# A change to a kernel

A Trainium2 kernel in raw Bass. Each change is traced through the code before it is run; then its result is given, and at the end why.

## The inputs

From the reference program:

~~~python
D_MODEL = 1024
BATCH = 1
SEQ = 512
DEPTH = 2
BLOCK = 128
A_WIDTH = D_MODEL // 2
A_HEAD_DIM = 64
A_HEADS = A_WIDTH // A_HEAD_DIM
A_KV_HEADS = A_HEADS // 4
WINDOW = 128
B_WIDTH = D_MODEL - A_WIDTH
SSM_GROUP = 16
SSM_GROUPS = B_WIDTH // SSM_GROUP
SSM_STATE = 64
DT_MIN = 0.001
DT_MAX = 0.1
C_WIDTH = D_MODEL
C_HEADS = A_HEADS
C_HEAD_DIM = C_WIDTH // C_HEADS
C_KV_HEADS = C_HEADS // 4
IDX_HEADS = 8
IDX_DIM = 64
TOPK_MAX = 256
NUM_BUCKETS = 32
REL_MAX_DIST = 1024
EPS = 1e-6
NEG_INF = -1e30
EVEN_SPLITS = (A_WIDTH, A_KV_HEADS * A_HEAD_DIM, A_KV_HEADS * A_HEAD_DIM, A_WIDTH, B_WIDTH, B_WIDTH)
ODD_SPLITS = (C_WIDTH, C_KV_HEADS * C_HEAD_DIM, C_KV_HEADS * C_HEAD_DIM, C_WIDTH,
              IDX_HEADS * IDX_DIM, IDX_DIM, IDX_HEADS)
N_EVEN = (DEPTH + 1) // 2
N_ODD = DEPTH // 2
HEAD_DIM = 64
N_HEADS_TOTAL = D_MODEL // HEAD_DIM
N_MEM_HEADS = 4
N_MIX_HEADS = N_HEADS_TOTAL - N_MEM_HEADS
D_MIX = N_MIX_HEADS * HEAD_DIM
MEM_TOKENS = 256
D_FF = 2816
def setup_inputs(seed=0):
    out = dict(first_inputs(seed))
    for name, value in second_inputs(seed + 1).items():
        if name != "x":
            out[name + "_2"] = value
    return out
def setup_inputs(seed=0):
    import zlib
    import numpy as np
    out = dict(_drawn_inputs(seed))
    spreads = {}
    factors = {'norm_g': 3.103,
     'ev_q_norm_g': 8.0,
     'ev_k_norm_g': 8.0,
     'ev_sinks': 4.864,
     'ev_ssm_log_dt': 3.827,
     'ev_ssm_a_re': 200.0,
     'ev_ssm_a_im': 3.757,
     'ev_ssm_b_re': 4.757,
     'ev_ssm_b_im': 4.728,
     'ev_ssm_c_re': 4.676,
     'ev_ssm_c_im': 4.864,
     'ev_glu_b': 8.0,
     'od_q_norm_g': 8.0,
     'od_k_norm_g': 8.0,
     'norm_mem_2': 4.65,
     'conv_b_2': 18.815,
     'norm_ffn_2': 3.645,
     'b_forget_2': 54.024}
    for name, (base, spread) in spreads.items():
        noise = np.random.default_rng([zlib.crc32(name.encode()), seed]).standard_normal(out[name].shape)
        drawn = base * np.exp(spread * noise) if base else spread * noise
        out[name] = __import__('jax').numpy.asarray(drawn.astype(out[name].dtype))
    for name, factor in factors.items():
        out[name] = (out[name] * factor).astype(out[name].dtype)
    return out
~~~

## The kernel

This version passes the check below. Parts that the changes do not touch are left out, as marked.

~~~python
import math
from contextlib import ExitStack
import numpy as np
import concourse.bass as bass
from concourse import mybir
F32 = mybir.dt.float32
F32R = mybir.dt.float32r
BF16 = mybir.dt.bfloat16
I32 = mybir.dt.int32
ALU = mybir.AluOpType
ACT = mybir.ActivationFunctionType
P = 128
S = 512
T = S // P
# ... lines 15 to 50 left out
class Weights:
# ... lines 52 to 59 left out
        self.used = ctx.enter_context(nc.semaphore("w_used"))
# ... lines 61 to 69 left out
    def load(self, sp, until):
        for n in range(self.sent, min(len(self.slots), until + RAW + SPLIT)):
            kk, nn, pieces = self.slots[n]
            if n >= RAW:
                sp.wait_ge(self.split_done, n - RAW + 1)
            dst = self.raw[:, n % RAW, 0:kk * nn].rearrange("p (k n) -> p k n", k=kk)
            for c, src in pieces:
                sp.dma_start(dst[:, :, c:c + src.shape[2]], src).then_inc(self.loaded[n % RAW], 16)
            self.sent = n + 1
# ... lines 79 to 98 left out
def block_kernel(nc, t, out):
    ctx = ExitStack()
    with ctx:
        sb = lambda name, shape, dt=F32: ctx.enter_context(nc.sbuf_tensor(name, shape, dt))
        sig = lambda name: Signal(ctx, nc, name)
        W = Weights(ctx, nc)
        def tiles(w, k0, kk):
            return w[k0 * P:(k0 + kk) * P, :].rearrange("(k p) n -> p k n", p=P)
        def wide(w, c0, width, kd=KD):
            first = len(W.slots)
            for c in range(c0, c0 + width, 256):
                n = min(256, c0 + width - c)
                W.add(kd, n, [(0, tiles(w, 0, kd)[:, :, c:c + n])])
            return first
        def deep(w, k_first, k_tiles):
            first = len(W.slots)
# ... lines 115 to 118 left out
            return first
        ev, od, fox, dil = t["ev_w_in"][0], t["od_w_in"][0], t["w_in_fox_2"][0], t["w_in_dil_2"][0]
        AW, CW, FW = AH * AD, CH * CD, FH * FD
        w_ev_u = wide(ev, AW + 256 + 512, 512)
        w_ev_q = wide(ev, 0, AW)
# ... lines 124 to 144 left out
        def deep_half(w, half, k_first, k_tiles):
            first = len(W.slots)
# ... lines 147 to 149 left out
            return first
# ... lines 151 to 158 left out
        for layer in range(2):
# ... lines 160 to 172 left out
            for part in range(2):
                first = len(W.slots)
# ... lines 175 to 177 left out
                w_up[layer, part] = first
# ... lines 179 to 184 left out
        ident = sb("ident", [P, P])
# ... lines 186 to 190 left out
        ps = ctx.enter_context(nc.psum_tensor("ps", [P, 8, 512], F32))
# ... lines 192 to 201 left out
        sem = lambda name: ctx.enter_context(nc.semaphore(name))
        counts = {}
        def tally(name, total):
            s, base = counts[name] if name in counts else (sem(name), 0)
# ... lines 206 to 209 left out
        def product(pe, o, w, x, start, stop, token_major):
            for i, (a, b) in enumerate(((w[0], x[0]), (w[0], x[1]), (w[1], x[0]))):
# ... lines 212 to 254 left out
        class Seam:
# ... lines 256 to 263 left out
            def turn(self, pe, tile):
                pe.wait_ge(self.scaled.s, self.scaled.at(tile + 1))
                for k in range(KD):
                    mm = pe.transpose(self.bank(k)[:, (tile % 2) * P:(tile % 2) * P + P], self.normed[:, tile % 2, k * P:(k + 1) * P],
                                      ident[:, :])
                    if tile % 2 == 1 and k % 2 == 1:
                        mm.then_inc(self.turned.s, 1)
            def begin(self, pe, slot, banks, half, n=P):
                hi, lo = W.parts(slot)
                for k in range(KD):
                    pe.wait_ge(self.x_ready.s, self.x_ready.at(KD * half + k + 1))
                    for j, bank in enumerate(banks):
# ... lines 276 to 278 left out
            def tensor(self, pe, first, banks, n=P):
# ... lines 280 to 286 left out
                self.begin_both(pe, first, banks, n)
            def begin_all(self, pe, first, banks):
                self.turn(pe, 0)
                self.turn(pe, 1)
                self.begin_both(pe, first, banks)
            def begin_both(self, pe, first, banks, n=P):
                pe.wait_ge(W.split_done, first + 1)
                self.begin(pe, first, banks[0:2], 0)
                self.turn(pe, 2)
                self.turn(pe, 3)
                pe.wait_ge(W.split_done, first + 2)
                self.begin(pe, first + 1, banks[2:], 0, n)
                self.begin(pe, first, banks[0:2], 1).then_inc(W.used, 1)
                self.begin(pe, first + 1, banks[2:], 1, n).then_inc(W.used, 1)
            def preload(self, act):
                linker(act, act_link)(act.activation(seam_stat[:, 0, 0:1], eps_col[:, 0:1], ACT.Sqrt))
            def scalar(self, act):
                link = linker(act, act_link)
                normed = self.normed
                def scaled(tile):
# ... lines 307 to 312 left out
                    link(act.activation(normed[:, tile % 2, :], h[:, tile, :], ACT.Square, accum_out=seam_stat[:, 0, tile:tile + 1]))
# ... lines 314 to 365 left out
        class EvenLayer:
            Q = 4
            C = S // Q
            N = 4 * T
            def __init__(self):
                self.at = at_a
                place = at_a
# ... lines 373 to 383 stand in the diff
                self.tm = place("s_tm", 66, [P, 4, 4, 32])
                self.bb = place("s_bb", 68, [P, 2, S])
                self.ub, self.uc = place("s_ub", 76, [P, 2, 2, 256]), place("s_uc", 80, [P, 2, 2, 256])
                self.cm = place("s_cmul", 84, [P, 2, 256])
                self.R, self.RI = place("s_R", 88, [P, 26, ST]), place("s_RI", 90, [P, ST], I32)
                self.RP = ps[:, 3, 0:26 * ST].rearrange("p (i j) -> p i j", j=ST)
                self.par, self.raw = place("s_par", 90.5, [P, 8, ST]), place("s_raw", 91.25, [P, 3, ST])
                self.tmp = [place(f"s_tmp{i}", kb, [P, S])[:, :] for i, kb in enumerate((76, 78, 74))]
                self.cs = nc.alloc_sbuf_tensor_at("s_cs", [P, 2, 4, S], F32, offset=h_at)
                X = [[place(f"s_X{i}", kb, [P, S])[:, :] for i, kb in pair] for pair in (((0, 12), (1, 88)), ((2, 84), (3, 86)))]
# ... lines 394 to 396 left out
                self.time = place("s_time", 74, [P, self.C])
                self.y_hi, self.y_lo = place("y_hi", 30, [P, 4, S], F32R), place("y_lo", 38, [P, 4, S], F32R)
                self.gb, self.val, self.gat = place("gate_b", 46, [P, 4, S]), place("glu_val", 54, [P, 4, S]), place("glu_gate", 22, [P, 4, S])
                self.window = place("window", 68, [P, AH, 2 * P])
                self.L, self.PT = place("a_L", 76, [P, 4, 2 * P]), place("a_PT", 80, [P, 2, 7 * P])
                self.stat = soft_stat
                self.bucket, self.rel = place("bucket", 0, [NB, BX]), place("rel", 2.5, [NB, AH])
                self.neg, self.brow = place("neg_rows", 2.75, [AH, 2, BX]), place("brow", 7.75, [AH, 2, BX])
                self.ident_in, self.cols_in, self.ssm_in, self.bc_in, self.rel_in, self.sink_in = (
                    sem("a_" + n) for n in ("ident_in", "cols_in", "ssm_in", "bc_in", "rel_in", "sink_in"))
                self.time_in, self.sum_in, self.eps_ready, self.zeroed, self.bias_made, self.brow_ready, self.rows_stored = (
                    sem("a_" + n) for n in ("time_in", "sum_in", "eps_ready", "zeroed", "bias_made", "brow_ready", "rows_stored"))
                self.window_in, self.h_in, self.sin_asked, self.sin_ready, self.b_ready, self.b_spread = (
# ... lines 410 to 417 stand in the diff
                    sem("a_" + n) for n in ("inv_ready", "spread", "spread_free", "scored", "logged", "expd"))
                self.scaled, self.turned, self.copied, self.summed, self.freed, self.glu_summed = (
                    sem("a_" + n) for n in ("scaled", "turned", "copied", "summed", "freed", "glu_summed"))
                self.glu_ready, self.gates_ready, self.joined, self.ga_ready = (
                    sem("a_" + n) for n in ("glu_ready", "gates_ready", "joined", "ga_ready"))
                self.x_in = [sem(f"a_x_in{i}") for i in range(T)]
                self.first = Seam(None, C_NORM_G, (0, 1, 2, 3), self.normed, self.x_in)
                b = []
                for slot in range(2):
# ... lines 427 to 434 stand in the diff
                def operand(k):
                    if k < 4:
                        return self.att_hi[:, k, :], self.att_lo[k][:, :]
                    return x_hi[:, k, :], x_lo[:, k, :]
                self.out = Out(w_ev_out, out_groups, operand, [(0, 1, 2, 3), (4, 5, 6, 7)])
                self.steps = [(pair, qb) for pair in range(4) for qb in range(T)]
                self.gate_first = self.unit(w_ev_gb[0], 0)
                self.gate_fill = {s: (self.gate_first + min(s // 2, 3), 4 * (s % 2)) for s in (0, 1, 2, 3, 4, 5, 14, 15)}
                self.glu_fill = {6 + n: n for n in range(8)}
            def unit(self, slot, j):
                return [(u[0], u[1]) for u in self.units].index((slot, j))
# ... lines 446 to 450 left out
            def sync(self, sp):
                for i in range(2):
                    sp.dma_start(h[:, i, :], t["x"][0][i * P:(i + 1) * P, :]).then_inc(self.x_in[i], 16)
                W.load(sp, -RAW - SPLIT + 1)
                for i in range(2, T):
                    sp.dma_start(h[:, i, :], t["x"][0][i * P:(i + 1) * P, :]).then_inc(self.x_in[i], 16)
                self.load_more(sp)
                W.load(sp, -RAW - SPLIT + 2)
# ... lines 459 to 464 stand in the diff
                sp.wait_ge(self.X_ready, 4)
                sp.wait_ge(self.y_made, 3)
                sp.wait_ge(self.evacuated, self.unit("v", 0) + 1)
                for i in range(T):
                    sp.dma_start(h[:, i, :], t["x"][0][i * P:(i + 1) * P, :]).then_inc(self.h_in, 16)
            def load_tables(self, act):
                for dst, src, arrival in ((self.rel[:, :], "rel_bias", self.rel_in), (self.bucket[:, :], "c_bucket", self.rel_in),
                                          (self.neg[:, :, :], "c_neg_rows", self.rel_in), (ident[:, :], "c_ident", self.ident_in),
# ... lines 473 to 479 left out
            def gpsimd(self, pool):
                pool.memset(self.ca[:, :, :, :], 0.0)
                pool.memset(self.bb[:, :, :], 0.0).then_inc(self.zeroed, 1)
            def tensor(self, pe):
                def dense(m):
                    slot, j, bank = self.units[m]
                    before = [i for i in range(m) if self.units[i][2] == bank]
# ... lines 487 to 497 stand in the diff
                        own_terms(bank)
                        return
                    if slot == "v":
                        pe.wait_ge(self.evacuated, self.unit(w_ev_v, 0) + 1)
                        for tile in range(T):
                            mm = pe.transpose(ps[:, bank, tile * P:(tile + 1) * P], self.vt[:, tile * P:(tile + 1) * P], ident[:, :])
                        mm.then_inc(self.block_done, 1)
                        return
                    if j == 0:
# ... lines 507 to 526 stand in the diff
                        for i in range(2):
                            for b in range(4):
                                c0 = 128 * k + 32 * b
                                mm = pe.matmul(ps[32 * b:32 * b + 32, bank, k * P:(k + 1) * P].rearrange("p (d n) -> p d n", d=4),
                                               self.bb[:, i, c0:c0 + 32], self.ca[:, 0:4, i, c0:c0 + 32], start=i == 0, stop=i == 1)
                    mm.then_inc(self.block_done, 1)
                def outputs(k):
                    y = self.y_bank[k]
                    pe.wait_ge(self.evacuated, self.unit("own", 0) + 1)
# ... lines 536 to 538 left out
                    else:
                        pe.wait_ge(self.y_ready, (1, 3)[k - 2])
                    for d in range(self.Q):
                        for b in range(4):
                            r = slice(32 * b, 32 * b + 32)
                            pe.matmul(ps[r, y, d * P:S], self.tm[r, k, d, :], self.u[r, k, 0:S - d * P], start=d == 0, stop=False,
                                      skip_group_check=True)
                    pe.wait_ge(self.X_ready, k + 1)
                    for s in range(self.Q):
                        for part in range(2):
                            for b in range(4):
                                c0 = 128 * k + 32 * b
                                mm = pe.matmul(ps[32 * b:32 * b + 32, y, s * P + 1:(s + 1) * P], self.ca[:, s + 1, part, c0:c0 + 32],
                                               self.X[k][part][:, b * P:b * P + P - 1], start=False, stop=s == 3 and part == 1,
                                               skip_group_check=True)
                    mm.then_inc(self.y_made, 1)
                def sq_sum(i):
                    pe.wait_ge(self.squared, i + 1)
# ... lines 557 to 568 stand in the diff
                        for e in range(2):
                            c = 12 * tile + 2 * i + e
                            mm = pe.matmul(ps[64 * e:64 * e + 64, 2 + 4 * (i % 2), tile * P:(tile + 1) * P],
                                           self.inv[:, c:c + 1].to_broadcast([P, 64]), ident[:, :], start=True, stop=True)
                    mm.then_inc(self.spread, 1)
# ... lines 574 to 578 left out
                self.first.begin_all(pe, w_ev_u, (4, 5, 6, 7))
# ... lines 580 to 582 left out
                sq_sum(0)
                sq_sum(1)
                for m in range(7, 16):
                    dense(m)
# ... lines 587 to 595 stand in the diff
                    spread(i)
                dense(19)
                dense(20)
                end_states(2)
# ... lines 600 to 618 left out
            def attend(self, pe):
                def scores(s):
                    pair, qb = self.steps[s]
                    k0, k1 = self.keys(qb)
                    if s == 0:
                        pe.wait_ge(self.evacuated, self.gate_first)
                        pe.wait_ge(self.v_free, 4)
                    else:
                        pe.wait_ge(self.logged, 2 * s)
                    for e in range(2):
                        r = slice(64 * e, 64 * e + 64)
                        pe.matmul(ps[:, e, 0:(k1 - k0) * P], self.q[r, pair, qb * P:(qb + 1) * P], self.k[r, pair // 2, k0 * P:k1 * P],
                                  start=True, stop=True).then_inc(self.scored, 1)
                def turn(s):
                    _, qb = self.steps[s]
                    k0, k1 = self.keys(qb)
                    if s == 0:
                        pe.wait_ge(self.y_ready, 2)
                    if s >= 2:
                        pe.wait_ge(self.copied, s - 1)
                    for e in range(2):
                        pe.wait_ge(self.scaled, 2 * s + e + 1)
                        for i in range(k1 - k0):
                            c0 = e * (k1 - k0) * P + i * P
                            mm = pe.transpose(ps[:, 2 + 2 * (s % 2), c0:c0 + P], self.L[:, (2 * s + e) % 4, i * P:(i + 1) * P], ident[:, :])
                    mm.then_inc(self.turned, 1)
                def values(pair):
# ... lines 646 to 649 left out
                    for kb in range(T):
                        n = P if kb == T - 1 else 2 * P
                        for e in range(2):
                            mm = pe.matmul(ps[64 * e:64 * e + 64, 3, kb * P:kb * P + n], self.v[:, kb, kv * AD:(kv + 1) * AD],
                                           self.PT[:, e, 2 * kb * P:2 * kb * P + n], start=kb == 0, stop=kb == T - 1, skip_group_check=True)
                            if kb == T - 1:
                                mm.then_inc(self.summed, 1)
                def gated(n):
                    half, i = divmod(n, 4)
# ... lines 659 to 714 left out
            def scalar(self, act):
# ... lines 716 to 722 left out
                    else:
                        act.wait_ge(self.block_done, self.told(m))
                    act.activation(dst, ps[:, bank, :], func).then_inc(self.evacuated, 1)
                def square(i, x):
# ... lines 727 to 733 stand in the diff
                    link(act.activation(self.cs[:, 0, k, :], self.cs[:, 0, k, :], ACT.Abs))
                    act.activation(self.cs[:, 0, k, :], self.cs[:, 0, k, :], ACT.Sin, scale=-6.283185,
                                   bias=pih_col[:, 0:1]).then_inc(self.table_ready, 1)
                def spread(dst, src, done):
                    for g in range(2):
                        r = slice(64 * g, 64 * g + 64)
# ... lines 740 to 743 left out
                self.first.preload(act)
                act.wait_ge(self.cols_in, 16)
                self.first.scalar(act)
                by_chunk = lambda x: x.rearrange("p (c s) -> p s c", s=self.Q)
                for m in range(4):
                    slot, j, bank = self.units[m]
                    act.wait_ge(W.used, slot + 1)
                    act.activation(self.u[:, m, :].rearrange("p (s c) -> p s c", s=self.Q), by_chunk(ps[:, bank, :]),
# ... lines 752 to 755 left out
                def spread_b(m):
                    act.wait_ge(self.b_ready, m + 1)
                    spread(self.bb if m == 0 else self.ca[:, 5 - m, :, :], self.ub[:, m % 2, :, :], self.b_spread)
                def spread_c(d):
                    act.wait_ge(self.c_ready, d + 1)
                    spread(self.ca[:, d, :, :], self.uc[:, d % 2, :, :], self.c_spread)
                def evacuate_t(j):
                    evacuate(self.unit("t", j), self.bt[:, j // 2, j % 2, :])
# ... lines 764 to 766 left out
                evacuate_q(0)
                square(0, self.q[:, 0, :])
                evacuate_q(1)
                act.wait_ge(self.zeroed, 1)
                spread_b(0)
# ... lines 772 to 784 stand in the diff
                spread_c(0)
                spread_c(1)
                for k in range(1, 4):
                    tables(k)
                slot, j, bank = self.units[16]
# ... lines 790 to 796 left out
                evacuate(17, self.ga[0][:, :])
                spread_c(2)
                act.wait_ge(self.sq_summed, 6)
                act.activation(self.inv[:, :], ps[:, 6, 0:T * 12], ACT.Sqrt, bias=eps_col[:, 0:1]).then_inc(self.root_ready, 1)
                spread_c(3)
                spread_c(4)
                evacuate(18, self.ga[1][:, :])
                evacuate(19, self.tm[:, :, :, :].rearrange("p k d n -> p (k d n)"))
                rows = lambda h0, n: bass.AP(bias_rows, (AH + h0) * BX + 1, [[1, P], [BX, n], [1, 2 * P]])
                act.dma_start(self.window[:, 0:6, :], rows(0, 6)).then_inc(self.window_in, 16)
# ... lines 807 to 823 stand in the diff
                    k0, k1 = self.keys(qb)
                    w = (k1 - k0) * P
                    for e in range(2):
                        hd = 2 * pair + e
                        x, y = self.stat[:, (2 * s + e) % 4, :], self.L[:, (2 * s + e) % 4, 0:w]
# ... lines 829 to 848 left out
                def glu(n):
                    half, i = divmod(n, 4)
# ... lines 851 to 858 left out
                for s in range(self.N):
# ... lines 860 to 866 left out
                    if s == 1:
                        act.wait_ge(self.y_ready, 4)
                        for k in range(4):
                            act.activation(self.u[:, k, :], self.u[:, k, :], ACT.Gelu_apprx_tanh).then_inc(self.gelu_done, 1)
# ... lines 871 to 874 left out
                for i in range(4):
                    act.activation(self.gb[:, i, :], self.gb[:, i, :], ACT.Silu).then_inc(self.gates_ready, 1)
            def vector(self, dve):
# ... lines 878 to 883 left out
                for a, root in enumerate((CD ** 0.5, AD ** 0.5)):
# ... lines 885 to 892 left out
                def exp_parts(z, power, frac, tmp):
# ... lines 894 to 906 left out
                    link(dve.tensor_copy(power, self.RI[:, :].bitcast(F32)))
                self.first.vector(dve)
# ... lines 909 to 954 left out
                a_ = (par[:, 4, :], par[:, 5, :])
                dve.wait_ge(self.bc_in, 32)
                dve.wait_ge(self.evacuated, 4)
                for m in range(4):
                    if m >= 2:
                        dve.wait_ge(self.b_spread, 2 * (m - 1))
                    re, im = (par[:, 2, :], par[:, 3, :]) if m == 0 else a_
# ... lines 962 to 974 left out
                def output_power(d):
                    if d >= 2:
                        dve.wait_ge(self.c_spread, 2 * (d - 1))
                    times(self.uc[:, d % 2, :, :], self.uc[:, (d + 1) % 2, :, :], *a_, -1).then_inc(self.c_ready, 1)
                    dve.wait_ge(self.c_ready, d + 1)
                def chunk_states(k):
                    by_j = lambda x: x.rearrange("p (b c) -> p b c", b=4)
                    if k >= 1:
                        dve.wait_ge(self.X_ready, k)
                    dve.wait_ge(self.v_made, k + 1)
# ... lines 985 to 994 left out
                    dve.tensor_tensor(by_j(t1), re, by_j(sin), ALU.mult).then_inc(self.v_free, 1)
                    dve.wait_ge(self.v_free, k + 1)
# ... lines 997 to 1003 left out
                    if k == 3:
                        dve.wait_ge(self.y_made, 2)
# ... lines 1006 to 1011 left out
                    dve.tensor_tensor(im, im, t2, ALU.add).then_inc(self.X_ready, 1)
                def skip(k):
                    dve.wait_ge(self.y_made, k + 1)
                    dve.scalar_tensor_tensor(self.u[:, k, :], self.u[:, k, :], col[:, C_SKIP + k:C_SKIP + k + 1], ps[:, self.y_bank[k], :],
                                             ALU.mult, ALU.add).then_inc(self.y_ready, 1)
# ... lines 1017 to 1023 left out
                dve.wait_ge(self.b_spread, 8)
# ... lines 1025 to 1028 left out
                dve.reciprocal(self.inv[:, :], self.inv[:, :]).then_inc(self.inv_ready, 1)
# ... lines 1030 to 1039 left out
            def weigh(self, dve):
# ... lines 1041 to 1066 left out
                def finish(pair):
                    dve.wait_ge(self.summed, 2 * (pair + 1))
                    dve.wait_ge(self.ga_ready, pair + 1)
                    g = self.ga[pair][:, :]
# ... lines 1071 to 1073 left out
                by_time = lambda x: x.rearrange("p (c s) -> p s c", s=self.Q)
                by_step = lambda x: x.rearrange("p (s c) -> p s c", s=self.Q)
                def y_split(k, part):
                    if part == 0:
                        dve.wait_ge(self.gelu_done, k + 1)
# ... lines 1079 to 1114 left out
        def at_a(name, kb, shape, dt=F32):
            return nc.alloc_sbuf_tensor_at(name, shape, dt, offset=arena_at + int(kb * KB))
        def at(name, kb, shape, dt=F32):
            return at_a(name, 10 + kb, shape, dt)
        class OddLayer:
# ... lines 1120 to 1129 left out
            def __init__(self, seam, out_):
                place = at_a
                self.seam, self.out = seam, out_
                self.gate, self.far = place("od_gate", 0, [P, 8, S]), place("od_bias", 16, [P, 2, S])
                self.v, self.unseen = place("od_v", 20, [P, T, 2 * CD]), place("unseen", 24, [P, T, S], BF16)
                self.qk = place("od_qk", 28, [P, 10, S])
                self.qi, self.ki = place("qi", 56, [P, 4, S]), place("ki", 64, [P, S])
                self.raw_wi = place("raw_wi", 66, [P, S])
                self.sq, self.inv = place("od_squares", 70, [P, 2, S]), place("od_inverse", 48, [P, S])
                self.seen, self.score = place("seen", 74, [P, 4, S]), place("score", 82, [P, 9 * P])
                self.top, self.wi = place("top", 86.5, [P, 8]), place("wi", 86.75, [P, T, IH])
                self.causal, self.ident_b = place("od_causal", 88, [P, S]), place("od_ident_b", 91, [P, P], BF16)
                self.L, self.PT = place("od_L", 82, [P, 4, S]), place("od_PT", 56, [P, 28 * P])
                self.stat = soft_stat
                self.causal_in, self.far_in = sem("o_causal_in"), [sem("o_far_in0"), sem("o_far_in1")]
                self.block_done, self.evacuated, self.wi_turned, self.wi_ready = (
                    sem("o_" + n) for n in ("block_done", "evacuated", "wi_turned", "wi_ready"))
                self.dotted, self.seen_ready, self.seen_used, self.squared, self.sq_summed = (
                    sem("o_" + n) for n in ("dotted", "seen_ready", "seen_used", "squared", "sq_summed"))
                self.root_ready, self.inv_ready, self.spread, self.spread_free = (
                    sem("o_" + n) for n in ("root_ready", "inv_ready", "spread", "spread_free"))
                self.scored, self.logged, self.expd, self.scaled = (sem("o_" + n) for n in ("scored", "logged", "expd", "scaled"))
                self.turned, self.copied, self.summed, self.freed, self.gated = (
                    sem("o_" + n) for n in ("turned", "copied", "summed", "freed", "gated"))
                self.zeroed = sem("o_zeroed")
# ... lines 1155 to 1157 left out
                for i, (slot, j) in enumerate(rest):
# ... lines 1159 to 1167 left out
                for hd, at_ in enumerate(self.FILL):
# ... lines 1169 to 1174 left out
            def scores_of(self, qb):
                first = (qb - 1) * (qb + 2) // 2
                return self.score[:, first * P:(first + qb + 1) * P]
            def sync(self, sp):
                sp.wait_ge(self.evacuated, 1)
                sp.dma_start(self.causal[:, :], t["c_causal"]).then_inc(self.causal_in, 16)
                W.load(sp, w_od_v)
                for hd in range(CH):
# ... lines 1183 to 1187 left out
                    if hd % 2 == 1:
                        W.load(sp, w_od_gate + hd // 2)
            def tensor(self, pe):
# ... lines 1191 to 1211 left out
                def dots(n):
# ... lines 1213 to 1217 left out
                    for e in range(2):
                        r = slice(64 * e, 64 * e + 64)
                        pe.matmul(ps[:, 4 + 2 * (n % 2) + e, 0:(qb + 1) * P], self.qi[r, i0 // 2, qb * P:(qb + 1) * P],
                                  self.ki[r, 0:(qb + 1) * P], start=True, stop=True).then_inc(self.dotted, 1)
                def sq_sum(i):
                    pe.wait_ge(self.squared, i + 1)
                    if i == 0:
                        pe.wait_ge(self.wi_ready, 1)
                    c0 = 20 - i
                    pe.matmul(ps[0:10, 3, :], head_sum[:, 1, c0:c0 + 10], self.sq[:, i % 2, :], start=i == 0, stop=i == 9).then_inc(self.sq_summed, 1)
                def spread(i):
# ... lines 1229 to 1233 left out
                    pe.matmul(ps[:, 4 + i % 4, :], ident[:, i:i + 1].to_broadcast([P, P]), self.inv[:, :],
                              start=True, stop=True).then_inc(self.spread, 1)
                self.seam.tensor(pe, w_od_qi[0], (4, 5, 6), ID + IH)
                for n in range(24):
                    m = self.ki_unit + 1 + n // 2
                    dense(m, 4 * (n % 2), 4 * (n % 2) + 4)
                    if n == 0:
                        pe.wait_ge(self.evacuated, self.ki_unit + 1)
                        for i in range(T):
                            mm = pe.transpose(ps[:, 3, i * IH:(i + 1) * IH], self.raw_wi[ID:ID + IH, i * P:(i + 1) * P],
                                              ident[ID:ID + IH, ID:ID + IH])
# ... lines 1245 to 1247 left out
                    if n % 2 == 1 and m > self.k_unit:
                        sq_sum(m - self.k_unit - 1)
                dense(self.v_unit)
                sq_sum(9)
# ... lines 1252 to 1263 left out
            def attend(self, pe):
# ... lines 1265 to 1277 left out
                def turn(u):
# ... lines 1279 to 1282 left out
                    for i in range(qb + 1):
                        mm = pe.transpose(ps[:, 4 + u % 2, i * P:(i + 1) * P], self.L[:, u % 4, i * P:(i + 1) * P], ident[:, :])
                    mm.then_inc(self.turned, 1)
                def values(hd):
# ... lines 1287 to 1290 left out
                    for kb in range(T):
                        c0 = (13 * (hd % 2) + 4 * kb) * P
                        mm = pe.matmul(ps[:, 6, kb * P:S], self.v[:, kb, kv * CD:(kv + 1) * CD], self.PT[:, c0:c0 + S - kb * P],
                                       start=kb == 0, stop=kb == T - 1, skip_group_check=True)
# ... lines 1295 to 1326 left out
            def scalar(self, act):
# ... lines 1328 to 1336 left out
                def square(i):
# ... lines 1338 to 1340 left out
                    act.activation(self.sq[:, i % 2, :], self.qk[:, i, :], ACT.Square).then_inc(self.squared, 1)
# ... lines 1342 to 1373 left out
                act.activation(self.inv[0:10, :], ps[0:10, 3, :], ACT.Sqrt, bias=eps_col[0:10, 0:1]).then_inc(self.root_ready, 1)
                evacuate(self.v_unit + 1, self.v[:, 2:4, :].rearrange("p t d -> p (t d)"))
                for i in range(4):
                    evacuate(self.gate_unit + i, self.gate[:, i, :], ACT.Silu)
                self.done, self.evacuate = done, evacuate
                self.soft(act)
            def soft(self, act):
# ... lines 1381 to 1386 left out
                def copy(u):
# ... lines 1388 to 1391 left out
                    c0 = (13 * (hd % 2) + qb) * P
                    act.activation(self.PT[:, c0:c0 + 3 * (qb + 1) * P].rearrange("p (k q) -> p k q", q=3 * P)[:, :, 0:P],
                                   ps[:, 4 + u % 2, 0:(qb + 1) * P].rearrange("p (k q) -> p k q", q=P), ACT.Copy).then_inc(self.copied, 1)
                def silu(i):
                    act.wait_ge(self.evacuated, self.gate_unit + i + 1)
                    act.activation(self.gate[:, i, :], self.gate[:, i, :], ACT.Silu).then_inc(self.gated, 1)
# ... lines 1398 to 1410 left out
            def vector(self, dve):
# ... lines 1412 to 1415 left out
                dve.memset(self.inv[:, :], 0.0).then_inc(self.zeroed, 1)
# ... lines 1417 to 1447 left out
                dve.reciprocal(self.inv[0:10, :], self.inv[0:10, :]).then_inc(self.inv_ready, 1)
# ... lines 1449 to 1499 left out
        causal, causal_in = at_a("causal", 0, [P, S]), sem("causal_in")
# ... lines 1501 to 1503 left out
        class Memory:
            def __init__(self, X, Y, open_):
# ... lines 1506 to 1509 left out
                self.arrived = (sem("mem_in0"), sem("mem_in1"))
                self.rooted, self.inverted, self.scaled = sem("mem_rooted"), sem("mem_inverted"), sem("mem_scaled")
                self.turned, self.hi_ready, self.ready = sem("mem_turned"), sem("mem_hi"), sem("mem_x")
                self.block_done, self.evacuated = sem("mem_block"), sem("mem_evacuated")
# ... lines 1514 to 1584 left out
        class Mixer:
            SEQ = (0, 1, "m0", "m1", 2, 3, 4, 5)
            N = 8 * T
            def __init__(self, layer):
# ... lines 1589 to 1599 left out
                if layer == 0:
# ... lines 1601 to 1604 left out
                    self.tables_in, self.soft_ready, self.cum_ready = sem("forget_in"), sem("forget_soft"), sem("cum_ready")
                else:
                    self.tmp, self.mask = at("rope_tmp", 44, [P, 2, S]), at("dilated_mask", 72, [P, S])
                    self.cos, self.sin, self.swap = at("rope_cos", 74, [P, S]), at("rope_sin", 76, [P, S]), at("rope_swap", 78, [P, P])
                    self.tables_in, self.swapped, self.swap_free, self.roped = (sem(n) for n in ("rope_in", "swapped", "swap_free", "roped"))
# ... lines 1610 to 1708 left out
            def tensor(self, pe):
# ... lines 1710 to 1718 left out
                def scores(s):
                    i, p, qb = self.steps[s]
                    if qb == 0:
# ... lines 1722 to 1727 left out
                        else:
                            place = [(id(d), tile) for d, tile, _ in self.rope_tiles].index((id(self.k), p))
                            pe.wait_ge(self.roped, place + 1)
# ... lines 1731 to 1924 left out
        class ConvFFN:
# ... lines 1926 to 1980 left out
            def scalar(self, act):
# ... lines 1982 to 1989 left out
                def gate_silu(u):
                    act.wait_ge(self.conv_done.s, self.conv_done.at(u + 1))
                    act.activation(cv[:, u % 4, 1, :], cv[:, u % 4, 1, :], ACT.Silu).then_inc(self.silu_done.s, 1)
# ... lines 1993 to 2030 left out
        class Final:
            def __init__(self, out_, gain_free):
                self.out, self.gain_free = out_, gain_free
                self.gain, self.res = at("final_gain", 72, [P, D]), at("res", 56, [P, T, D])
                self.gain_in, self.rooted, self.ready, self.stored = (sem(n) for n in ("gain_in", "final_rooted", "res_ready", "y_stored"))
            def load(self, sp):
                sp.wait_ge(self.gain_free.s, self.gain_free.at(2 * Mixer.N))
                src = t["norm_final_2"].rearrange("(a d) -> a d", a=1).to_broadcast([P, D])
                sp.dma_start(self.gain[:, :], src).then_inc(self.gain_in, 16)
# ... lines 2040 to 2143 left out
def constants():
# ... lines 2145 to 2167 left out
    inv = f(1) / (f(10000.0) ** (np.arange(0, 64, 2, dtype=f) / f(64)))
# ... lines 2169 to 2203 left out
~~~

## The check

Each version is built for the chip and then run in the instruction-level simulator with its race detector on. The run must end, and the outputs must be finite and agree with the reference within bounds. A version can fail by a data race, a semaphore race, a deadlock, NaN or inf, wrong values, a read of memory that it has not written, or a refusal by the build. The simulator fills memory that was never written with NaN and refuses most reads of bytes that still belong to an earlier tile. The race detector takes semaphore waits and drains, with what follows from them, as order. Queue order serves between TensorE's matmuls and transposes, except in the row-tile case below; on another engine it does not order a compute instruction's write after an earlier compute instruction's read, whatever the distance. It also counts as data races, when nothing orders them, two engines on one PSUM bank and 32-partition quadrant, reads included; two matmuls from different row tiles of one tiling mode into one bank and quadrant; and two Pool instructions in which different Q7 cores both read or both write the same 16 partitions, the cores being counted from each operand's start partition. A wait on an engine's compute instruction covers its earlier compute instructions. Most reads of SBUF or PSUM bytes last written under another tensor's name are refused, padding included.

## Change 1, to the kernel above

~~~diff
--- before.py
+++ after.py
@@ -373,11 +373,13 @@
                 self.normed = place("a_normed", 30, [P, 2, D])
                 self.q, self.k = place("a_q", 0, [P, 4, S]), place("a_k", 8, [P, 2, S])
                 self.v = place("a_v", 12, [P, T, 2 * AD])
-                gate_at = (18, 20, 14, 16)
+                gate_at = (14, 16, 18, 20)
                 self.ga = [place(f"a_gate{i}", kb, [P, S]) for i, kb in enumerate(gate_at)]
                 self.att_hi = place("att_hi", 0, [P, 4, S], F32R)
                 self.att_lo = [place(f"att_lo{i}", kb, [P, S], F32R) for i, kb in enumerate(gate_at)]
-                self.sq, self.inv = place("a_squares", 14, [P, 2, S]), place("a_inverse", 91.5, [P, T * 12])
+                self.stack = place("u_stack", 14, [P, 4, 4, P])
+                self.sq = [place(f"a_squares{i}", kb, [P, S]) for i, kb in enumerate((72, 86))]
+                self.inv = place("a_inverse", 91.5, [P, T * 12])
                 self.u = place("a_u", 22, [P, 4, S])
                 self.bt = place("s_bt", 30, [P, 4, 2, S])
                 self.ca = place("s_ca", 46, [P, 5, 2, S])
@@ -410,8 +412,8 @@
                     sem("a_" + n) for n in ("window_in", "h_in", "sin_asked", "sin_ready", "b_ready", "b_spread"))
                 self.c_ready, self.c_spread, self.turns_ready, self.table_ready, self.last_window_in = (
                     sem("a_" + n) for n in ("c_ready", "c_spread", "turns_ready", "table_ready", "last_window_in"))
-                self.v_made, self.v_first, self.v_free, self.X_ready, self.y_made, self.y_ready, self.gelu_done = (
-                    sem("a_" + n) for n in ("v_made", "v_first", "v_free", "X_ready", "y_made", "y_ready", "gelu_done"))
+                self.v_made, self.stacked, self.v_free, self.X_ready, self.y_made, self.y_ready, self.gelu_done = (
+                    sem("a_" + n) for n in ("v_made", "stacked", "v_free", "X_ready", "y_made", "y_ready", "gelu_done"))
                 self.split_y, self.block_done, self.evacuated, self.squared, self.sq_summed, self.root_ready = (
                     sem("a_" + n) for n in ("split_y", "block_done", "evacuated", "squared", "sq_summed", "root_ready"))
                 self.inv_ready, self.spread, self.spread_free, self.scored, self.logged, self.expd = (
@@ -427,8 +429,8 @@
                     for j in range(2):
                         b.append((w_ev_u + slot, j, 4 + 2 * slot + j))
                 ga, gb = w_ev_ga, w_ev_gb
-                b += [(w_ev_q, 0, 0), (w_ev_q, 1, 1), (w_ev_q + 1, 0, 2), ("t", 0, 0), ("t", 1, 1), (w_ev_q + 1, 1, 2)]
-                b += [("t", 2, 0), ("t", 3, 1), ("t", 4, 2), ("t", 5, 0), ("t", 6, 1), ("t", 7, 2)]
+                b += [(w_ev_q, 0, 0), (w_ev_q, 1, 1), (w_ev_q + 1, 0, 2), (w_ev_q + 1, 1, 0)]
+                b += [("t", j, (1 + j) % 3) for j in range(8)]
                 b += [(w_ev_k, 0, 0), (ga[0], 0, 1), (ga[0], 1, 0), ("own", 0, 1), (w_ev_v, 0, 0), (ga[1], 0, 1), (ga[1], 1, 0), ("v", 0, 1)]
                 b += [(gb[0], 0, 5), (gb[0], 1, 7), (gb[1], 0, 5), (gb[2], 0, 6)]
                 self.units = b
@@ -459,6 +461,11 @@
                 sp.wait_ge(self.brow_ready, 1)
                 for a in range(2):
                     sp.dma_start(bias_rows[a, :, :], self.brow[:, a, :]).then_inc(self.rows_stored, 16)
+                W.load(sp, w_ev_q - 1)
+                sp.wait_ge(self.evacuated, 4)
+                for b in range(4):
+                    for i in range(self.Q):
+                        sp.dma_start(self.stack[32 * i:32 * i + 32, :, b, :], self.u[32 * b:32 * b + 32, :, i * P:(i + 1) * P]).then_inc(self.stacked, 16)
                 W.load(sp, w_ev_q)
                 sp.wait_ge(self.rows_stored, 32)
                 W.load(sp, w_glu)
@@ -487,11 +494,14 @@
                     if before:
                         pe.wait_ge(self.evacuated, before[-1] + 1)
                     if slot == "t":
-                        power, part = divmod(j, 2)
-                        pe.wait_ge(self.b_spread, 2 * power + 2)
-                        pad = self.bb if power == 0 else self.ca[:, 5 - power, :, :]
-                        for k in range(4):
-                            mm = pe.transpose(ps[:, bank, k * P:(k + 1) * P], pad[:, part, k * P:(k + 1) * P], ident[:, :])
+                        k, part = divmod(j, 2)
+                        pe.wait_ge(self.b_spread, 8)
+                        for b in range(4):
+                            c0 = k * P + 32 * b
+                            for power in range(4):
+                                pad = self.bb if power == 0 else self.ca[:, 5 - power, :, :]
+                                r = slice(96 - 32 * power, 128 - 32 * power)
+                                mm = pe.matmul(ps[r, bank, b * P:(b + 1) * P], pad[:, part, c0:c0 + 32], ident[:, :], start=True, stop=True)
                         mm.then_inc(self.block_done, 1)
                         return
                     if slot == "own":
@@ -507,20 +517,17 @@
                         pe.wait_ge(W.split_done, slot + 1)
                     self.dense_part(pe, m, 0, KD)
                 def end_states(k):
-                    pe.wait_ge(self.evacuated, self.unit("t", 7) + 1)
-                    if k >= 1:
+                    pe.wait_ge(self.evacuated, self.unit("t", 2 * k + 1) + 1)
+                    if k == 0:
+                        pe.wait_ge(self.stacked, 256)
+                    else:
                         pe.wait_ge(self.v_free, k)
-                    for first in range(2):
-                        if first:
-                            pe.wait_ge(self.v_first, k + 1)
+                    for b in range(4):
                         for part in range(2):
-                            for s in range(self.Q):
-                                for b in (first, first + 2):
-                                    r = slice(32 * b, 32 * b + 32)
-                                    c0 = 256 * (b % 2) + P * part
-                                    mm = pe.matmul(ps[:, 4 + b // 2, c0:c0 + P], self.bt[r, 3 - s, part, k * P:(k + 1) * P],
-                                                   self.u[r, k, s * P:(s + 1) * P], start=s == 0, stop=s == 3)
-                        mm.then_inc(self.v_made if first else self.v_first, 1)
+                            c0 = 256 * (b % 2) + P * part
+                            mm = pe.matmul(ps[:, 4 + b // 2, c0:c0 + P], self.bt[:, k, part, b * P:(b + 1) * P], self.stack[:, k, b, :],
+                                           start=True, stop=True)
+                    mm.then_inc(self.v_made, 1)
                 def own_terms(bank):
                     pe.wait_ge(self.c_spread, 8)
                     for k in range(4):
@@ -557,12 +564,13 @@
                     if i == 0:
                         pe.wait_ge(self.evacuated, 4)
                     for tile in range(T):
-                        mm = pe.matmul(ps[:, 6, 12 * tile + 2 * i:12 * tile + 2 * i + 2], self.sq[:, i % 2, tile * P:(tile + 1) * P],
+                        mm = pe.matmul(ps[:, 6, 12 * tile + 2 * i:12 * tile + 2 * i + 2], self.sq[i % 2][:, tile * P:(tile + 1) * P],
                                        head_sum[:, 0, 20:22], start=True, stop=True)
                     mm.then_inc(self.sq_summed, 1)
                 def spread(i):
                     if i == 0:
                         pe.wait_ge(self.inv_ready, 1)
+                        pe.wait_ge(self.evacuated, self.unit("t", 7) + 1)
                     if i >= 2:
                         pe.wait_ge(self.spread_free, i - 1)
                     for tile in range(T):
@@ -587,9 +595,10 @@
                 sq_sum(2)
                 end_states(0)
                 dense(16)
+                sq_sum(3)
                 dense(17)
-                for i in range(3, 6):
-                    sq_sum(i)
+                sq_sum(4)
+                sq_sum(5)
                 end_states(1)
                 dense(18)
                 for i in range(6):
@@ -727,7 +736,7 @@
                     act.wait_ge(self.evacuated, self.q_unit(i) + 1)
                     if i >= 2:
                         act.wait_ge(self.sq_summed, i - 1)
-                    act.activation(self.sq[:, i % 2, :], x, ACT.Square).then_inc(self.squared, 1)
+                    act.activation(self.sq[i % 2][:, :], x, ACT.Square).then_inc(self.squared, 1)
                 def tables(k):
                     act.wait_ge(self.turns_ready, k + 1)
                     act.activation(self.cs[:, 1, k, :], self.cs[:, 0, k, :], ACT.Sin, scale=6.283185)
@@ -772,13 +781,11 @@
                 square(1, self.q[:, 1, :])
                 spread_b(1)
                 evacuate_q(2)
-                evacuate_t(0)
-                evacuate_t(1)
                 spread_b(2)
                 spread_b(3)
                 square(2, self.q[:, 2, :])
                 evacuate_q(3)
-                for j in range(2, 8):
+                for j in range(8):
                     evacuate_t(j)
                 square(3, self.q[:, 3, :])
                 tables(0)
@@ -807,17 +814,18 @@
                 act.wait_ge(self.X_ready, 1)
                 evacuate(20, self.vt)
                 evacuate(21, self.ga[2][:, :])
+                for i in range(3):
+                    act.wait_ge(self.evacuated, (18, 19, 22)[i])
+                    act.activation(self.ga[i][:, :], self.ga[i][:, :], ACT.Silu).then_inc(self.ga_ready, 1)
                 evacuate(22, self.ga[3][:, :])
                 act.wait_ge(self.y_made, 1)
                 evacuate(23, self.v[:, :, :].rearrange("p t d -> p (t d)"))
                 act.wait_ge(self.X_ready, 4)
                 act.dma_start(self.window[:, 6:8, :], rows(6, 2)).then_inc(self.last_window_in, 16)
-                for i in range(4):
-                    act.wait_ge(self.evacuated, (18, 19, 22, 23)[i])
-                    act.activation(self.ga[i][:, :], self.ga[i][:, :], ACT.Silu).then_inc(self.ga_ready, 1)
+                act.activation(self.ga[3][:, :], self.ga[3][:, :], ACT.Silu).then_inc(self.ga_ready, 1)
                 self.soft(act)
             def q_unit(self, i):
-                return (4, 5, 6, 9, 16, 16)[i]
+                return (4, 5, 6, 7, 16, 16)[i]
             def soft(self, act):
                 def probs(s):
                     pair, qb = self.steps[s]
~~~

### Trace

1. Hunks in order.
   - Layout: `gate_at` becomes (14, 16, 18, 20). `u_stack` [P,4,4,128] is 8 KiB at 14..22. The squares move to 72 and 86, 2 KiB each. `inv` stays at 91.5.
   - Semaphores: `v_first` goes and `stacked` comes.
   - Units: q3 becomes unit 7, and t0..t7 become units 8..15 on banks 1,2,0,1,2,0,1,2.
   - `sync`: sixteen DMAs copy `u` to `stack`.
   - `dense("t")`: 32-column matmuls against `ident`, to 32-row outputs.
   - `end_states`: full-height matmuls from `bt` and `stack`.
   - `sq_sum` and `spread`: new square handles, plus a wait on t7's evacuation.
   - PE order: `sq_sum(3)` comes before `dense(17)`.
   - ACT: the order of the t evacuations, the Silus of ga[0..2] earlier, that of ga[3] alone, and `q_unit`.

2. Values. For "t", power p goes to rows 96-32p..128-32p, so row group i holds power 3-i. The DMA puts `u[32b:32b+32, :, i*P:(i+1)*P]` in row group i, which is step s=i. The product pairs step s with power 3-s, as the old `bt[r, 3 - s, ...]` did. `evacuate_t(j)` writes `bt[:, j // 2, j % 2, :]`, now k and part. The matmul reads `bt[:, k, part, b*P:(b+1)*P]`: for k=0, b=0 it is states 0..127, and for k=3, b=3 it is columns 384..511 from t6 and t7. The sums agree.

3. Legality of the matmuls. `pad[:, part, c0:c0+32]` has K=128 and M=32. Output starts are 0, 32, 64 and 96, where the Trainium skill places column tiles. All use the full row span, so no two row tiles meet in one bank. In `end_states`, each matmul is a whole group (start and stop) on its own columns. A first matmul clears only bits, not data, so the earlier quarters of banks 4 and 5 survive. The two-phase `v_first` split existed for K=32 row tiles, which are gone.

4. Is the stack filled before it is read? SP does `wait_ge(self.evacuated, 4)`, after which units 0..3 are in `u`. Sixteen DMAs of 16 give 256, and `end_states(0)` waits for 256. Only the full total is awaited, so partial counts do not matter. Together they write four row groups × four b × all k, which is every byte. Later writes to `u` are `skip` and Gelu, behind `y_made`, and PE's `stacked` wait precedes those matmuls.

5. Could SP stall the weights? `W.load(sp, w_ev_q - 1)` sends the slots below w_ev_q-1+RAW+SPLIT, which includes q's, before the wait for evacuated 4. That wait needs only the u units. `end_states(0)` waits on SP, but SP waits on nothing later than ACT's fourth evacuation there. No cycle appears.

6. Do the gates overwrite the stack early? stack[k] occupies 14+2k, exactly ga[k].
   - ga[0] is evacuated after unit 17. PE issues `end_states(0)` before `dense(16)` and `dense(17)`, and a wait on PE covers earlier instructions.
   - ga[1] is unit 18, after `end_states(1)`.
   - ga[2] is unit 21, and `end_states(2)` follows `dense(20)`.
   - ga[3] is unit 22 and needs `end_states(3)` first. That order is in lines left out; the printed lines do not contradict it.

7. The squares. The last reader of 86..88 is `sq_sum(5)`. X pair 1, at 84 and 86, is first written in `chunk_states(1)` after `v_made` 2. PE issues `sq_sum(4)`, `sq_sum(5)`, `end_states(1)` in that order, so v_made 2 covers them. Address 72..74 lies under window heads 4 and 5. The window DMA is on ACT after `act.wait_ge(self.sq_summed, 6)`. `bb` ends at 72 exactly and `s_tmp2` begins at 74. Reuse within the squares: `square(i)` waits for sq_summed i-1, which is the reader of the same half two trips back.

8. Banks and counts. Unit 10 (t2, bank 0) waits for unit 7's evacuation, count 8. Unit 11 (bank 1) waits for count 9. ACT evacuates 4, 5, 6, 7, then 8..15, so counts match unit numbers, and `q_unit` (4,5,6,7,16,16) agrees. `spread(0)` writes bank 2, last held by t7, and the added wait for 16 closes it. `end_states(k)` waits for 10, 12, 14, 16: both parts of its k. Removed with the old `end_states` is the wait for all of t at k=0; PE's in-order later waits restore it where needed.

9. ACT against PE for deadlock. t0 waits for `b_spread` 8. ACT reaches `spread_b(3)` after `evacuate_q(2)`, whose unit 6 PE issues before any t. `square(2)` needs sq_summed 1, issued before unit 7. `square(3)` needs 2. PE's `sq_sum(3)` waits for squared 4, which ACT reaches after the t evacuations and before `tables(0)`. The loop does not close on itself.

10. The Silus. For i=0..2 the waits 18, 19 and 22 are met by ACT's own evacuations 17, 18 and 21. For ga[3] the old wait for 23 is gone. Does a read of ga[3] follow its write with no order? Between them stand the wait for y_made 1, `evacuate(23)` (another ACT instruction), and the wait for X_ready 4. `dense(23)` itself waits only for 22 (bank 1) and 21. X_ready 4 hangs on `end_states(3)` and `outputs(1)`, whose further waits are partly left out. A semaphore path from evacuation 22 is therefore not proved by the printed lines. The Trainium skill asks for a semaphore, or on VectorE found one intervening instruction enough; for ScalarE's plain output it gives no distance. The check's stated queue-order exclusion names a write after an earlier read, whereas this is a read after a write, with one full ACTIVATE and two cross-engine waits between. It stays open and is the main doubt.

11. Space: the squares, stack and `inv` stay inside already occupied arena addresses, and one semaphore replaces another.

12. Weighing. Arithmetic, counts, banks and DMA totals all hold. The riskiest new memory access is the gates over the stack, closed for ga[0..2] by PE order before `block_done` or `W.used`, while the order for ga[3] is unseen. The dropped wait before ga[3]'s Silu is the only candidate fault, a data race if no left-out wait and no queue distance orders it. The forecast leans narrowly to a pass.

Verdict before the run: it passes the check (chance of passing: 57 in 100).

### Result

The version failed with a data race.

~~~text
RaceCondition: Single-core race (core 0)
READ(a_gate3_59) without proper synchronization with prior op WRITE(a_gate3_59) which is Activation instruction #96, but this READ is only synchronized with Activation instructions through #92.
Prior Instruction I-12155 : ACT Activation wait:S[w_used]>=8 out=[dt.float32@a_gate3_59_set:[[512, 128], [1, 512]]] in=[dt.float32@ps_set:[[4096, 128], [1, 512]], 0, 1, 0] func=ActivationFunctionType.Copy  update:S[a_evacuated]++1
Current Instruction I-12161 : ACT Activation out=[dt.float32@a_gate3_59_set:[[512, 128], [1, 512]]] in=[dt.float32@a_gate3_59_set:[[512, 128], [1, 512]], 0, 1, 0] func=ActivationFunctionType.Silu  update:S[a_ga_ready]++1
~~~

## Trying a fix

Step 10 left this open. The read is the Silu on `self.ga[3]` (`a_gate3_59`, I-12161), ordered only through Activation #92. The write is #96, `evacuate(22, self.ga[3][:, :])` (I-12155), on the same engine. The dropped wait for count 23 of `a_evacuated` must return.

~~~diff
--- before.py
+++ after.py
@@ -823,4 +823,5 @@
                 act.wait_ge(self.X_ready, 4)
                 act.dma_start(self.window[:, 6:8, :], rows(6, 2)).then_inc(self.last_window_in, 16)
+                act.wait_ge(self.evacuated, 23)
                 act.activation(self.ga[3][:, :], self.ga[3][:, :], ACT.Silu).then_inc(self.ga_ready, 1)
                 self.soft(act)
~~~

The increment of `evacuate(22)` is number 23 on `a_evacuated`, so the wait puts that write before the Silu's read. The increment of `evacuate(23)` does not spoil the count, as one engine's completions are covered in order and the old code waited alike. ACT has issued the evacuation already, so no deadlock arises. The first three Silus keep their waits. The remaining risk is a second fault that the first hid, in the stack, the squares or left-out attention lines. Chance of passing: 77 in 100.

The patched version passed the check.

The run confirms the restored wait as enough for the check; the patched version was not run on a chip. It cures the fault: `act.wait_ge(self.evacuated, 23)` orders the fourth Silu behind its producer, as before the change. The wait holds ACT there until that evacuation completes. The stack, the new squares and the three early Silus all stay, tested only together with this line.

## Why change 1 failed

The deciding rule is the check's: it takes semaphore waits and drains, with what follows from them, as order, and names queue order as serving only between TensorE instructions, except across row tiles.

Before the change, the i=3 turn of the Silu loop protected the read with `act.wait_ge(self.evacuated, (18, 19, 22, 23)[i])`.

On a chip the effect is unclear. The Trainium skill's VectorE page reports stale reads between consecutive dependent operations, removed by one intervening Vector instruction. Here `evacuate(23)` intervenes, on ScalarE.

The trace in hindsight. Step 10 found the pair: "the old wait for 23 is gone". It then suggested that the named exclusion, a write after an earlier read, might leave a read after a write free, offered `evacuate(23)` and two waits as distance, and left the matter open. The run shows that the distance on ACT gave nothing here.

The printed code pointed the same way. `dense(23)` needs counts 22 and 21; the printed `outputs` asks for the "own" unit, count 20; `end_states(3)` asks for count 16 through t7. None covers count 23, and the diff deletes the wait that did. Step 12 ranked this as the only candidate and still leaned to a pass.

To carry over. When a change splits a loop whose body pairs a wait with an activation, list each iteration's wait value and check that every moved iteration is still ordered after its producer by a wait, a drain or what follows from them, even when the producer is on the same queue of an engine other than TensorE.
